# A change to a kernel

A Trainium2 kernel in raw Bass. Each change is traced through the code before it is run; then its result is given, and at the end why.

## The inputs

From the reference program:

~~~python
D_MODEL = 1024
BATCH = 1
SEQ = 512
DEPTH = 1
POOL_WIDTH = D_MODEL // 2
POOL_WINDOWS = (2, 4, 8, 16)
N_POOL_GROUPS = len(POOL_WINDOWS)
POOL_GROUP = POOL_WIDTH // N_POOL_GROUPS
HEAD_DIM = 64
N_HEADS = (D_MODEL // 2) // HEAD_DIM
N_KV = 2
HEADS_PER_KV = N_HEADS // N_KV
Q_WIDTH = N_HEADS * HEAD_DIM
KV_WIDTH = N_KV * HEAD_DIM
CMP_STRIDE = 16
CMP_BLOCK = 2 * CMP_STRIDE
CMP_HIDDEN = 4 * HEAD_DIM
SLC_BLOCK = 64
N_SELECT = 16
WINDOW = 512
Q_BLOCK = SLC_BLOCK
ALIBI_MAX = 8.0
MIX_SIZES = (POOL_WIDTH, Q_WIDTH, KV_WIDTH, KV_WIDTH, KV_WIDTH, KV_WIDTH, KV_WIDTH, KV_WIDTH, 3 * N_HEADS, 2 * D_MODEL)
MIX_IN = sum(MIX_SIZES)
V_SLOTS = (3, 5, 7)
D_FF = 2816
ALPHA = (2.0 * DEPTH) ** 0.25
BETA = (8.0 * DEPTH) ** -0.25
LN_EPS = 1e-5
NEG = -1e30
FORCE = 1e9
kernel_name = 'hybrid_pool_nsa_macaron_block'
~~~

The reference program's inputs, by name, type and shape:

~~~text
x: float32 [1, 512, 1024]
c: float32 [1, 1024]
ln_in_g: float32 [1024]
ln_in_b: float32 [1024]
w_ada: float32 [1, 1024, 9216]
b_ada: float32 [1, 9216]
ffn1_w_in: float32 [1, 1024, 5632]
ffn1_w_out: float32 [1, 2816, 1024]
ln1_g: float32 [1, 1024]
ln1_b: float32 [1, 1024]
w_mix_in: float32 [1, 1024, 3864]
pool_w: float32 [1, 4, 128, 128]
pool_scale: float32 [1, 512]
cmp_pos_k: float32 [1, 32, 64]
cmp_k_w1: float32 [1, 2048, 256]
cmp_k_w2: float32 [1, 256, 64]
cmp_pos_v: float32 [1, 32, 64]
cmp_v_w1: float32 [1, 2048, 256]
cmp_v_w2: float32 [1, 256, 64]
w_branch_a: float32 [1, 512, 1024]
w_branch_b: float32 [1, 512, 1024]
w_mix_out: float32 [1, 1024, 1024]
ln2_g: float32 [1, 1024]
ln2_b: float32 [1, 1024]
ffn2_w_in: float32 [1, 1024, 5632]
ffn2_w_out: float32 [1, 2816, 1024]
ln3_g: float32 [1, 1024]
ln3_b: float32 [1, 1024]
~~~

## The kernel

This version passes the check below. Parts that the changes do not touch are left out, as marked.

~~~python
import math
from contextlib import ExitStack
import numpy as np
import concourse.bass as bass
from concourse import mybir
F32 = mybir.dt.float32
F32R = mybir.dt.float32r
ALU = mybir.AluOpType
ACT = mybir.ActivationFunctionType
AX = mybir.AxisListType
P = 128
D = 1024
T = 512
KT = D // P
TT = T // P
F = 2816
FT = F // P
HEADS, HEAD = 8, 64
GROUPS = 2
HPG = HEADS // GROUPS
STRIDE = 16
N_CMP = T // STRIDE - 1
CPAD = 32
HID_T = 2
PAIRS = 16
WINDOWS = (2, 4, 8, 16)
NEG = -1e30
EPS = 1e-5
ALPHA = 2.0 ** 0.25
GELU_A, GELU_B = math.sqrt(2.0 / math.pi), 0.044715
OUT_SPLIT = (8, 7, 7)
IN_PANELS = 2 * FT
OUT_PANELS = 3 * KT
MIX = ["kc", "vc", "u0", "u1", "u2", "u3", "gate", "q0", "q1", "q2", "q3", "kslc", "kwin",
       "vslc", "poolw", "vwin"]
MIX8 = [n for n in MIX if n != "poolw"]
MIX_BANK = {n: i if i < 8 else i % 2 for i, n in enumerate(MIX8)}
B_FFN1 = 0
B_MIX = B_FFN1 + IN_PANELS + OUT_PANELS
B_BRANCH = B_MIX + len(MIX)
B_MIXOUT = B_BRANCH + 3 * KT
B_FFN2 = B_MIXOUT + KT
N_PANELS = B_FFN2 + IN_PANELS + OUT_PANELS
assert B_MIX % 4 == 0 and B_FFN2 % 4 == 0
C_BADA, C_LNG, C_LNB, C_PSCALE, C_C = 0, 72, 104, 136, 140
N_COLS = 148
LNS = 4
P_OFF = [0, 128, 384, 768]
P_LEN = 1280
PAIR_UNITS = [(j, br) for j in range(HPG) for br in range(2)]
NPU = len(PAIR_UNITS)
TURNS = [(0, (0, 1)), (1, (0, 1)), (3, (0,)), (3, (1,)), (2, (0,)), (2, (1,))]
TURN_BANK = [4, 5, 7]
PT_T = 3 * P
PT_LEN = 13 * P
O_BANK = 6
FIRST = 6
HALF = T // 2
GROUP = 4
LATE = {1: [7], 2: [5, 6, 7]}
GROUP_BANK = {1: [0, 1, 2, 3], 2: [2, 3, 4, 5]}
SUM_BANK = 6
ROW_BANK = {1: [7, 5], 2: [7, 1]}
LOW_BANK = {1: 4, 2: 0}
SUMS_AT, ROWS_AT = (4, 1), (13, 5)
# ... lines 66 to 70 left out
LOW_DVE = [[0, 5], [0]]
LOW_POOL = [[k for k in range(KT) if k not in LOW_DVE[h]] for h in range(2)]
FIRST_LOADS = [("a", 0), ("p", 0), ("a", 1), ("p", 1), ("a", 2), ("a", 3), ("p", 2), ("a", 4), ("a", 5), ("p", 3),
               ("a", 6), ("a", 7), ("p", 4), ("p", 5), ("p", 6)]
FIRST_SPLITS = [[1], [2], [3], [4], [], [5], [6], []]
AHEAD = 2
WARM, WARM_AGAIN = 10, 5
TOKEN_ACT = [1, 3]
LAST_ACT = [0, 2, 4, 6]
SBUF_BASE = 16512
O_X = SBUF_BASE
O_HHI = O_X + 4 * KT * T
O_HLO = O_HHI + 4 * KT * T
O_RAW = O_HLO + 4 * KT * T
O_WHI = O_RAW + 2 * 4096
O_WLO = O_WHI + 4 * 4096
O_ADARAW = O_WLO + 4 * 4096
O_ACC = O_ADARAW + 3 * 2048
O_SCR = O_ACC + 3 * 4096
O_REGION = O_SCR + 4 * 2048
O_CONST = O_REGION + 2 * FT * 4 * T
MORE_LOADS = {B_MIX: 1, B_MIX + 1: 1, B_MIX + 2: 1, B_MIX + 3: 1,
              B_FFN2: 2, B_FFN2 + 1: 1, B_FFN2 + 2: 2, B_FFN2 + 3: 1, B_FFN2 + 4: 3, B_FFN2 + 5: 3}
def loads_of(p):
    return p // 2 + 1 + sum(n for q, n in MORE_LOADS.items() if q <= p and (p - q) % 2 == 0)
def late_loads(base, odd):
    return base // 2 + 1 + sum(n for q, n in MORE_LOADS.items() if q < base + 6 and (q - odd) % 2 == 0)
def part(h):
    return slice(HALF * h, HALF * h + HALF)
def low_ready(L, h, k):
    if k in LOW_DVE[h]:
        return "dve", len(LOW_DVE[0] + LOW_DVE[1]) * (L - 1) + len(LOW_DVE[0]) * h + LOW_DVE[h].index(k) + 1
    return "pool", len(LOW_POOL[0] + LOW_POOL[1]) * (L - 1) + len(LOW_POOL[0]) * h + LOW_POOL[h].index(k) + 1
def need(eng, sem, value):
    if not isinstance(value, int) or value > 0:
        eng.wait_ge(sem, value)
def build(nc, xT, cols, ada_w, ada1, ffn_in, ffn_out, mix_w, pool_w, branch_w, mixout_w,
          w1, w2, pos, ident_in, dist_in, cbias_in, cmask_in, icnt_in, out):
    with ExitStack() as ctx:
        def at(name, shape, offset, dt=F32):
            return nc.alloc_sbuf_tensor_at(name, shape, dt, offset=offset)
        ctx.enter_context(nc.sbuf_tensor("whole", [P, 53200], F32))
        X = at("X", [P, KT, T], O_X)
# ... lines 114 to 121 left out
        hh = at("hh", [P, KT, T], O_ADARAW)
        hbuf = at("hbuf", [P, KT, T], O_REGION + 20480)
        act_hi = at("act_hi", [P, FT, T], O_REGION, F32R)
        act_lo = at("act_lo", [P, FT, T], O_REGION + FT * 2048, F32R)
        ada_first = [at(f"ada_first{k}", [P, KT, 2 * P], O_REGION + (8192 * k if k < 2 else 20480 + 8192 * k))
                     for k in range(KT)]
        R = O_REGION
        cpad = at("cpad", [P, KT, 32], R + 86016)
        arow = at("arow", [P, KT, 2 * P], O_ACC)
        sqsum = at("sqsum", [P, T], R + 16384)
        pick = at("pick", [P, 2], R + 89088)
        first_b = at("first_b", [P, 8], R + 89600)
        qT = at("qT", [P, 4, T], R)
        kT = at("kT", [P, 2, T], R + 8192)
        V = at("V", [P, 2, TT, P], R + 12288)
# ... lines 137 to 139 left out
        PT = at("PT", [P, 2, 2, PT_LEN], O_ADARAW)
# ... lines 141 to 149 left out
        G = at("G", [P, TT, 24], R + 55808)
# ... lines 151 to 164 left out
        ident = at("ident", [P, P], o)
        ones = at("ones", [P, P], o + 512)
        VC = at("VC", [P, P], o + 1024)
        colv = at("colv", [P, N_COLS], o + 1536)
# ... lines 169 to 179 left out
        psum = ctx.enter_context(nc.psum_tensor("psum", [P, 8, T], F32))
        def bank(n, w=T):
            return psum[:, n, 0:w]
        def sem(name):
            return ctx.enter_context(nc.semaphore(name))
# ... lines 185 to 187 left out
        x_landed = [sem(f"x_landed{i}") for i in range(4)]
        ident_landed = sem("ident_landed")
        const_landed = sem("const_landed")
        cols_landed = sem("cols_landed")
        mixc_landed = sem("mixc_landed")
        out_stored = sem("out_stored")
        split_hi = sem("split_hi")
        split_done = sem("split_done")
        panels_used = sem("panels_used")
        memset_done = sem("memset_done")
        c_tanh = sem("c_tanh")
        ada_used = sem("ada_used")
        ada_acc_start = sem("ada_acc_start")
        ada_cols = sem("ada_cols")
        ada_taken = sem("ada_taken")
        dve_chain = sem("dve_chain")
        act_chain = sem("act_chain")
        s_added = sem("s_added")
        q_added = sem("q_added")
        sq_done = sem("sq_done")
        x_squared = sem("x_squared")
        h0_made = sem("h0_made")
        h0_hi = sem("h0_hi")
        stats_ready = sem("stats_ready")
        stats_small = sem("stats_small")
        rows_ready = sem("rows_ready")
        rows_copied = sem("rows_copied")
        pick_made = sem("pick_made")
        cpad_made = sem("cpad_made")
        x_summed = sem("x_summed")
        x_sums_taken = sem("x_sums_taken")
        x_stats = sem("x_stats")
        first_rows = sem("first_rows")
        first_rows_taken = sem("first_rows_taken")
        first_cols = sem("first_cols")
        first_mod = sem("first_mod")
        last_columns = sem("last_columns")
        sq_last = sem("sq_last")
        q_last = sem("q_last")
        tokens_turned = sem("tokens_turned")
        shift_made = sem("shift_made")
        tokens_act = sem("tokens_act")
        tokens_dve = sem("tokens_dve")
# ... lines 231 to 301 left out
        ADA_BASE = {1: 0, "mix": 48, 2: 96}
        N_ADA = {1: 6, "mix": 6, 2: 2}
        ADA_CHUNK = {1: 2, "mix": 5, 2: 8}
        ADA_SLOT = {1: [0, 0, 0], "mix": [16, 16, 16], 2: [32, 32, 32]}
        def ada_slot_count(phase, step, q):
            per = 2 if N_ADA[phase] == 6 else 1
            return ADA_SLOT[phase][q % 3] + per * step + q // 3 + 1
        def in_base(n):
            return B_FFN1 if n == 1 else B_FFN2
        def chunk_base(n):
            return 0 if n == 1 else FT
        @block.sync
        def _(sp):
            def panel(p, src, width=1024, slot=None):
                need(sp, split_done, p - 1)
                sp.dma_start(raw[:, slot, 0:width], src).then_inc(raw_landed[slot], 16)
            def ada_unit(phase, step, q):
                u = ADA_BASE[phase] + N_ADA[phase] * step + q
                need(sp, ada_used, u - (2 if N_ADA[phase] == 6 else 1))
                col = (ADA_CHUNK[phase] + q // 2) * 1024 + (q % 2) * 512
                sp.dma_start(ada_raw[:, q % 3, :], ada_w[step, :, col:col + 512]).then_inc(
                    ada_landed[q % 3], 16)
            def feed_forward(n):
                base = in_base(n)
                def step(it, with_ada, with_panels=True):
                    for j in range(4):
                        c = 2 * it + 2 + j // 2
                        if with_panels:
                            panel(base + 4 * it + 4 + j, ffn_in[n - 1, c, j % 2, :, :], slot=j % 2)
                        if with_ada:
                            per = N_ADA[n]
                            for q in ([0, 1], [2], [3, 4], [5])[j]:
                                if q < per:
                                    ada_unit(n, it, q)
# ... lines 336 to 402 left out
            def branch_panel(i):
                m, j = divmod(i, 3)
                if m < KT:
                    src = branch_w[m, :, :] if j == 2 else mix_w[k8 + 2 * m + j, :, :]
                    panel(B_BRANCH + i, src, slot=(B_BRANCH + i) % 2)
# ... lines 408 to 427 left out
        def _(gp):
            gp.memset(ones[:, :], 1.0).then_inc(memset_done, 1)
            gp.memset(cpad[:, :, :], 0.0).then_inc(memset_done, 1)
            gp.memset(inv[:, 0:2], 0.5 / D)
            gp.memset(inv[:, 2:4], 1.0 / D).then_inc(memset_done, 1)
            def split(p, slot):
                gp.wait_ge(split_hi, p + 1)
                gp.tensor_tensor(w_lo[:, slot, :], raw[:, slot % 2, :], w_hi[:, slot, :].bitcast(F32),
                                 ALU.subtract).then_inc(split_done, 1)
# ... lines 437 to 449 left out
            def alibi(j, heads=(0, 1)):
                if j >= 2:
                    gp.wait_ge(shifted, 16 * (j - 1))
                if j == 1:
                    gp.wait_ge(v_turned, 2)
                for hd in heads:
                    gp.tensor_scalar(abias[j % 2][:, hd, :], dist[:, :], 2.0 ** -(HPG * hd + j + 1), None,
                                     ALU.mult).then_inc(bias_made, 1)
            def normalize(u):
                for t in range(TT - 1):
                    gp.wait_ge(scales_made, 3 * u + 1 + t // 2)
                    for hd in range(2):
                        n = 8 * u + 2 * t + hd
                        pr = Pr[:, u % 2, hd, P_OFF[t]:P_OFF[t] + P * (t + 1)]
                        gp.tensor_scalar(pr, pr, pscl[:, n:n + 1], None, ALU.mult).then_inc(probs_pool, 1)
            def low(L, h, m):
                gp.wait_ge(h_hi_done, 8 + 16 * (L - 1) + 8 * h + m + 1)
                gp.tensor_tensor(h_lo[:, m, part(h)], hh[:, m, part(h)], h_hi[:, m, part(h)].bitcast(F32),
                                 ALU.subtract).then_inc(h_low_pool, 1)
# ... lines 469 to 496 left out
        def _(pe):
            def product(o_, wslot, kk, xh, xl, first, last):
                ws = slice(kk * P, (kk + 1) * P)
                pe.matmul(o_, w_hi[:, wslot, ws], xh, start=first, stop=False)
                pe.matmul(o_, w_hi[:, wslot, ws], xl, start=False, stop=False)
                return pe.matmul(o_, w_lo[:, wslot, ws], xh, start=False, stop=last)
            def panel_over_h(p, wslot, b, h_wait=None):
                pe.wait_ge(split_done, p + 1)
                for k in range(KT):
                    if h_wait is not None:
                        pe.wait_ge(h_split, h_wait + k + 1)
                    ins = product(bank(b), wslot, k, h_hi[:, k, :], h_lo[:, k, :], k == 0, k == KT - 1)
                ins.then_inc(panels_used, 1)
            def turn_modulation(s, b, taken):
                need(pe, ada_taken, taken)
                for m in range(8):
                    ins = pe.transpose(psum[:, b + m // 4, (m % 4) * P:(m % 4) * P + P],
                                       acc[:, s, m * P:(m + 1) * P], ident[:, :])
                ins.then_inc(ada_cols, 1)
            def first_modulation_rows(k):
                b = 6 + k % 2
                pe.wait_ge(ada0_landed[k], 16)
                if k == 0:
                    pe.wait_ge(cpad_made, 1)
                if k >= 2:
                    pe.wait_ge(first_mod, k - 1)
                for r in range(KT):
                    q = r % 4
                    ins = pe.matmul(psum[32 * q:32 * q + 32, b, 0:2 * P], cpad[:, r, :],
                                    ada_first[k][:, r, :], start=(r < 4), stop=(r >= 4))
                ins.then_inc(first_rows, 1)
            def first_modulation_cols(k):
                b = 6 + k % 2
                pe.wait_ge(first_rows_taken, k + 1)
                for i in range(2):
                    ins = pe.matmul(psum[:, b, 2 * P + 2 * i:2 * P + 2 * i + 2], arow[:, k, P * i:P * i + P],
                                    ones[:, 0:2], start=True, stop=True)
                ins.then_inc(first_cols, 1)
            def first_norm():
                for m in range(KT):
                    if m % 2 == 0:
                        pe.wait_ge(x_landed[m // 2], 16)
                    q = 32 * (m % 2)
                    pe.matmul(psum[q:q + 32, 0, :], ones[:, 0:32], X[:, m, :], start=(m < 2), stop=(m >= 6))
                    pe.wait_ge(x_squared if m % 2 else sq_done, m // 2 + 1)
                    ins = pe.matmul(psum[64 + q:96 + q, 0, :], ones[:, 0:32], hbuf[:, m, :],
                                    start=(m < 2), stop=(m >= 6))
                ins.then_inc(x_summed, 1)
            def first_norm_columns():
                pe.wait_ge(pick_made, 5)
                pe.wait_ge(x_sums_taken, 1)
                for t in range(TT):
                    ins = pe.matmul(psum[:, 1, 2 * t:2 * t + 2], sqsum[:, t * P:(t + 1) * P], pick[:, :],
                                    start=True, stop=True)
                ins.then_inc(x_stats, 1)
            def first_norm_row(i):
                pe.wait_ge(stats_small, i + 1)
                for t in range(TT):
                    ins = pe.matmul(psum[:, 2 + i, t * P:(t + 1) * P], st[:, (0, 5)[i], t:t + 1].broadcast_to([P, P]),
                                    ident[:, :], start=True, stop=True)
                ins.then_inc(rows_ready, 1)
            def last_norm():
                def columns(b, col, src, tiles=range(TT)):
                    for t in tiles:
                        ins = pe.matmul(psum[:, b, col + 2 * t:col + 2 * t + 2], src[:, t * P:(t + 1) * P], inv[:, 2:4],
                                        start=True, stop=True)
                    return ins
                def turn(t, tiles):
                    for m in tiles:
                        ins = pe.transpose(psum[:, 2 * t + m // 4, (m % 4) * P:(m % 4) * P + P],
                                           X[:, m, t * P:(t + 1) * P], ident[:, :])
                    return ins
                pe.wait_ge(s_added, S0[3] + 6)
                columns(6, 0, scr[:, 0, :]).then_inc(stats_ready, 1)
# ... lines 571 to 575 left out
                for half in range(2):
                    for t in range(TT):
                        if half == 0 and t == 3:
                            pe.wait_ge(var_done, 6)
                        turn(t, range(4 * half, 4 * half + 4)).then_inc(tokens_turned, 1)
# ... lines 581 to 589 left out
            def turned_sums(L, h):
                late = len(LATE[L])
                for i, added in enumerate((sum_half, q_half)):
                    pe.wait_ge(added, ZH0[L] + late * (h + 1))
                    for t in range(2):
                        to = HALF * i + P * t
                        ins = pe.transpose(psum[:, SUM_BANK, to:to + P], scr[:, i, HALF * h + P * t:HALF * h + P * t + P],
                                           ident[:, :])
                ins.then_inc(stats_ready, 1)
            def rows(L, h):
                pe.wait_ge(stats_small, 2 * L + h + 1)
                for i in range(2):
                    for t in range(2):
                        to = HALF * i + P * t
                        ins = pe.transpose(psum[:, ROW_BANK[L][h], to:to + P],
                                           st[:, (7, 6)[i], 2 * h + t:2 * h + t + 1].broadcast_to([P, P]), ident[:, :])
                ins.then_inc(rows_ready, 1)
            def beside(L, h, step):
                if step == SUMS_AT[h]:
                    turned_sums(L, h)
                if step == ROWS_AT[h]:
                    rows(L, h)
            def group(L):
                p0 = (B_MIX, B_FFN2)[L - 1]
                for h in range(2):
                    for k in range(KT):
# ... lines 616 to 618 left out
                        else:
                            pe.wait_ge(h_low_pool, count)
                        if h == 0 and k % 2 == 0:
                            pe.wait_ge(split_done, p0 + k // 2 + 1)
                        for m in range(GROUP):
                            ins = product(psum[:, GROUP_BANK[L][m], part(h)], k // 2, GROUP * (k % 2) + m,
                                          h_hi[:, k, part(h)], h_lo[:, k, part(h)], k == 0, k == KT - 1)
                        if h == 1 and k % 2 == 1:
                            ins.then_inc(panels_used, 1)
                        if h == 0:
                            beside(L, 1, k)
            def feed_forward(n):
                base, cb = in_base(n), chunk_base(n)
                def chunk(it, c2, b, taken=None):
                    c = 2 * it + c2
                    need(pe, hidden_made, cb + c - 1 if taken is None else taken)
                    for gu in range(2):
                        panel_over_h(base + 2 * c + gu, 2 * c2 + gu, b + gu)
                if n == 1:
                    for i in range(FIRST * KT):
                        k, m = divmod(i, FIRST)
                        if m == 0:
                            pe.wait_ge(h_split, k + 1)
                        if m == 1 and k + 1 < KT:
                            first_modulation_cols(k + 1)
                            if k + AHEAD < KT:
                                first_modulation_rows(k + AHEAD)
                        if i in (2, 3):
                            pe.wait_ge(rows_copied, i - 1)
                        if i % 8 == 0:
                            pe.wait_ge(split_done, base + i // 8 + 1)
                        ins = product(bank(m), (i // 8) % 4, i % 8, h_hi[:, k, :], h_lo[:, k, :], k == 0, k == KT - 1)
                        if i % 8 == 7:
                            ins.then_inc(panels_used, 1)
                    chunk(1, 1, 6, 0)
                    chunk(2, 0, 0, cb + 1)
                    chunk(2, 1, 2, cb + 2)
                else:
                    group(2)
                    pe.wait_ge(xhat_done, 40)
                    for k in range(KT):
                        if k % 4 == 0:
                            pe.wait_ge(split_done, base + GROUP + k // 4 + 1)
                        for gu in range(2):
                            ins = product(bank(gu), k // 4, 2 * (k % 4) + gu, h_hi[:, k, :], h_lo[:, k, :],
                                          k == 0, k == KT - 1)
                        if k % 4 == 3:
                            ins.then_inc(panels_used, 1)
# ... lines 667 to 676 left out
                def out_tiles(it):
                    for m4 in range(3 if it == 1 and n == 1 else 4):
                        m = 4 * it + m4
                        if it == 0 and m4 < N_ADA[n] // 2:
                            turn_modulation(m4, 6, ada0 + m4)
                        if not isinstance(it, int) or m >= 2:
                            pe.wait_ge(z_done, zb + m - 1)
                        k = 0
                        for j, kn in enumerate(OUT_SPLIT):
                            i = 3 * m4 + j
                            pe.wait_ge(split_done, ob + 12 * it + i + 1)
                            if it == 0 and m4 == 0:
                                pe.wait_ge(act_split, cb + k + kn)
                            for kk in range(kn):
# ... lines 691 to 697 left out
                if n == 1:
                    for h in range(2):
                        pe.wait_ge(z_done, 6 + h)
                        k = 0
                        for j, kn in enumerate(OUT_SPLIT):
                            if h == 0:
                                pe.wait_ge(split_done, ob + 21 + j + 1)
                            for kk in range(kn):
                                ins = product(psum[:, 5 - h, part(h)], 1 + j, kk, act_hi[:, k, part(h)],
                                              act_lo[:, k, part(h)], k == 0, k == FT - 1)
                                if h == 1 and kk == kn - 1:
                                    ins.then_inc(panels_used, 1)
                                elif k == FT - 1:
# ... lines 711 to 717 left out
            for i in range(WARM):
                pe.matmul(psum[:, 7, 0:P], ones[:, :], ones[:, :], start=True, stop=True)
            first_norm()
            first_norm_columns()
            first_modulation_rows(0)
            pe.wait_ge(ident_landed, 16)
            first_norm_row(0)
            first_modulation_cols(0)
            first_norm_row(1)
            first_modulation_rows(1)
            for i in range(WARM_AGAIN):
                pe.matmul(psum[:, 1, 0:P], ones[:, :], ones[:, :], start=True, stop=True)
            feed_forward(1)
            pidx = {name: B_MIX + i for i, name in enumerate(MIX)}
            def k8_panel(name):
                n = MIX8.index(name)
                if name in ("q1", "q2"):
                    pe.wait_ge(kv_blocks, 4 if name == "q1" else 8)
                elif n > KT:
                    pe.wait_ge(act_evac, n - 3)
                elif name == "u3":
                    pe.wait_ge(xhat_done, 24)
                p = pidx[name]
                panel_over_h(p, p % 4, MIX_BANK[name])
# ... lines 742 to 790 left out
            def score(u, t):
                j, br = PAIR_UNITS[u]
                w = P * (t + 1)
                if u:
                    b = 2 * (t % 2)
                    pe.wait_ge(shifted, 2 * (4 * u + t - 1))
                    if u == 1 and t == 0:
                        pe.wait_ge(act_evac, MIX8.index("vwin") - 1)
                    if u == 1 and t == 1:
                        pe.wait_ge(v_taken, 2)
                else:
# ... lines 802 to 842 left out
            def turn(u, i):
# ... lines 844 to 846 left out
                else:
                    pe.wait_ge(probs_dve, 2 * u + heads[-1] + 1)
                if u == 0 and i < 2:
                    pe.wait_ge(cmp_PT_taken, i + 1)
                elif u == 0 and i == 2:
                    pe.wait_ge(poolout_split, 4)
                elif i in (0, 5):
# ... lines 854 to 863 left out
            def weigh(u):
# ... lines 865 to 874 left out
                for kt in (3, 0, 1, 2):
                    if kt == 0:
                        pe.wait_ge(turned_act, 4 * u + 4)
                    for hd in range(2):
# ... lines 879 to 885 left out
                        ins = pe.matmul(psum[halves[hd], O_BANK, kt * P:T].rearrange("p (t c) -> p t c", c=P),
                                        V[:, br, kt, halves[hd]], pt,
                                        start=False, stop=(br == 1 and kt == TT - 2))
                ins.then_inc(o_made, 1)
            for s in range(1, NPU + 1):
# ... lines 891 to 943 left out
            for h in range(2):
                for i, m in enumerate(LATE[2]):
                    p = B_MIXOUT + m
                    if h == 0 and i < 2:
                        pe.wait_ge(z_done, Z0[2] + m - 1)
                    else:
# ... lines 950 to 961 left out
        def _(act):
            chain = [0]
            def link(ins):
                chain[0] += 1
                ins.then_inc(act_chain, 1)
                act.wait_ge(act_chain, chain[0])
            def split(p, slot, filled):
                act.wait_ge(raw_landed[slot % 2], 16 * filled)
                need(act, panels_used, p - 3)
                act.activation(w_hi[:, slot, :], raw[:, slot % 2, :], ACT.Copy).then_inc(split_hi, 1)
            todo = [0]
            def split_before(used):
                while todo[0] < min(used + 3, N_PANELS):
                    p = todo[0]
                    split(p, p % 4, loads_of(p))
                    todo[0] += 1
            def wait_used(used):
                split_before(used)
                act.wait_ge(panels_used, used)
            def square(L, m):
                act.wait_ge(z_done, Z0[L] + m + 1)
                if m >= 2:
                    act.wait_ge(q_added, QA0[L] + max(m - 2, 1))
                act.activation(scr[:, 2 + m % 2, :], X[:, m, :], ACT.Square).then_inc(sq_done, 1)
            def first_row(k):
                act.wait_ge(first_rows, k + 1)
                act.activation(arow[:, k, :], psum[:, 6 + k % 2, 0:2 * P],
                               ACT.Copy).then_inc(first_rows_taken, 1)
            def norm():
                act.wait_ge(var_done, 1)
                act.activation(psum[:, 1, 24:28], psum[:, 1, 20:24], ACT.Sqrt).then_inc(std_done, 1)
                first_row(0)
                split(0, 0, 1)
                def make_h(m):
                    act.wait_ge(xhat_done, m + 1)
                    act.wait_ge(first_mod, m + 1)
                    act.activation(hbuf[:, m, :], X[:, m, :], ACT.Identity,
                                   bias=mod[:, 1, m:m + 1], scale=mod[:, 0, m:m + 1]).then_inc(h_made, 1)
                def make_hi(m):
                    act.wait_ge(h_made, m)
                    act.activation(h_hi[:, m, :], hbuf[:, m, :], ACT.Copy).then_inc(h_hi_done, 1)
                act.wait_ge(scaled, 1)
                act.activation(scr[:, 2, :], bank(2), ACT.Copy).then_inc(rows_copied, 1)
                act.wait_ge(first_mod, 1)
                for h in range(2):
                    act.wait_ge(h0_made, h + 1)
                    act.activation(h_hi[:, 0, part(h)], psum[:, 4 + h, part(h)], ACT.Identity,
                                   bias=mod[:, 1, 0:1]).then_inc(h_hi_done if h else h0_hi, 1)
                first_row(1)
                act.wait_ge(xhat_done, 1)
                act.activation(scr[:, 3, :], bank(3), ACT.Copy).then_inc(rows_copied, 1)
                todo[0] = 1
                for m in range(KT):
                    for p in FIRST_SPLITS[m]:
                        split(p, p % 4, loads_of(p))
                        todo[0] += 1
                    if m + 1 < KT:
                        make_h(m + 1)
                        make_hi(m + 1)
                    if m + AHEAD < KT:
                        first_row(m + AHEAD)
                act.wait_ge(mod_ready, 1)
                for m in range(KT):
                    scale_x(0, m)
            def scale_x(L, m):
                act.wait_ge(xhat_done, (8, 24, 40)[L] if L else m + 1)
                act.activation(X[:, m, :], X[:, m, :], ACT.Identity,
                               bias=mod[:, 3, m:m + 1], scale=mod[:, 2, m:m + 1]).then_inc(x_scaled, 1)
            def square_half(L, i, h):
                m = LATE[L][i]
                n = ZH0[L] + len(LATE[L]) * h + i
                act.wait_ge(z_half, n + 1)
                if m < KT - 1:
                    act.wait_ge(q_added, QA0[L] + m - 2)
                to = psum[:, ROW_BANK[L][h], 0:HALF] if m == KT - 1 else scr[:, 2 + m % 2, part(h)]
                act.activation(to, X[:, m, part(h)], ACT.Square).then_inc(sq_half, 1)
            def norm_halves(L):
                p0 = (B_MIX, B_FFN2)[L - 1]
                late = len(LATE[L])
                def root(h):
                    act.wait_ge(var_done, 2 * L + h)
                    act.activation(psum[:, ROW_BANK[L][h], 10:12], psum[:, ROW_BANK[L][h], 8:10],
                                   ACT.Sqrt).then_inc(std_done, 1)
                def make_first(h):
                    act.wait_ge(xhat_done, 8 + 16 * (L - 1) + 8 * h + 1)
                    act.activation(h_hi[:, 0, part(h)], X[:, 0, part(h)], ACT.Identity,
                                   bias=mod[:, 1, 0:1], scale=mod[:, 0, 0:1]).then_inc(h_hi_done, 1)
                def make(h, m):
                    act.wait_ge(xhat_done, 8 + 16 * (L - 1) + 8 * h + m + 1)
                    to = psum[:, LOW_BANK[L], 0:HALF] if m in LOW_DVE[h] else hh[:, m, part(h)]
                    act.activation(to, X[:, m, part(h)], ACT.Identity,
                                   bias=mod[:, 1, m:m + 1], scale=mod[:, 0, m:m + 1]).then_inc(h_made, 1)
                    act.wait_ge(h_made, 7 + 14 * (L - 1) + 7 * h + m)
                    act.activation(h_hi[:, m, part(h)], to, ACT.Copy).then_inc(h_hi_done, 1)
                for i in range(late):
                    square_half(L, i, 0)
# ... lines 1058 to 1111 left out
            def feed_forward(n):
                base, cb = in_base(n), chunk_base(n)
                def chunk(it, c2, b=None):
                    c = 2 * it + c2
                    if not (isinstance(c, int) and c == 0):
                        act.wait_ge(hidden_made, cb + c)
                        act.activation(act_hi[:, c - 1, :] if isinstance(c, int) else
                                       act_hi[:, bass.ds(c - 1, 1), :].rearrange("p o t -> p (o t)"),
                                       scr[:, 1 - c2, :], ACT.Copy).then_inc(act_hi_done, 1)
                    if b is None:
                        split(base + 2 * c + 3, (2 * c2 + 3) % 4, late_loads(base, 1) + c + 1)
# ... lines 1123 to 1153 left out
                act.wait_ge(hidden_made, cb + FT)
                act.activation(act_hi[:, FT - 1, :], scr[:, (FT - 1) % 2, :], ACT.Copy).then_inc(act_hi_done, 1)
            act.dma_start(colv[:, :], cols[:, :]).then_inc(cols_landed, 16)
            act.dma_start(ident[:, :], ident_in[:, :]).then_inc(ident_landed, 16)
# ... lines 1158 to 1160 left out
            for m in range(0, KT, 2):
                act.wait_ge(x_landed[m // 2], 16)
                act.activation(hbuf[:, m, :], X[:, m, :], ACT.Square).then_inc(sq_done, 1)
            norm()
            feed_forward(1)
# ... lines 1166 to 1171 left out
            def taken(name):
                return B_MIX + MIX.index(name) + 1
            def take_u(g):
                act.activation(pads[:, g % 2, 16:528], bank(2 + g), ACT.Copy).then_inc(act_evac, 1)
            def pool_high(g):
                act.wait_ge(pool_delta, g + 2)
                act.activation(pool_hi[:, g, :], pads[:, 2 + g % 2, 16:528], ACT.Copy).then_inc(pool_hi_done, 1)
            def take_q(j):
                wait_used(taken(f"q{j}"))
                act.activation(qT[:, j, :], bank(MIX_BANK[f"q{j}"]), ACT.Copy, scale=HEAD ** -0.5).then_inc(act_evac, 1)
            wait_used(B_MIX + GROUP)
            act.wait_ge(pool_delta, 1)
# ... lines 1184 to 1206 left out
            def take_k(br, name):
                wait_used(taken(name))
                act.activation(kT[:, br, :], bank(MIX_BANK[name]), ACT.Copy).then_inc(act_evac, 1)
            take_k(0, "kslc")
            act.wait_ge(cmp_shifted, 1)
            act.activation(Pc[:, :, :, 0:N_CMP], Pc[:, :, :, 0:N_CMP], ACT.Exp).then_inc(cmp_exp, 1)
            take_k(1, "kwin")
            def exp_head(u, t, hd):
                n = 8 * u + 2 * t + hd
                act.wait_ge(shifted, n + 1)
                pr = Pr[:, u % 2, hd, P_OFF[t]:P_OFF[t] + P * (t + 1)]
                act.activation(pr, pr, ACT.Exp, bias=nmax[:, n:n + 1], scale=-1.0,
                               accum_out=psumv[:, n:n + 1]).then_inc(exp_done, 1)
            def exps(u, t):
                exp_head(u, t, 0)
                exp_head(u, t, 1)
            def take_turned(u, i):
                if u >= 2:
                    act.wait_ge(o_made, u - 1)
                act.wait_ge(turned, 6 * u + i + 1)
                t, heads = TURNS[i]
                w = P * (t + 1)
                dst = PT[:, u % 2, heads[0]:heads[-1] + 1, PT_T * t:PT_T * t + w]
                src = bank(TURN_BANK[i % 3], w * len(heads)).rearrange("p (h c) -> p h c", c=w)
                act.activation(dst, src, ACT.Copy).then_inc(turned_act, 1)
            def take_heads(j):
                act.wait_ge(o_made, 2 * j + 2)
                act.activation(o_hi[:, j, :], bank(O_BANK), ACT.Copy).then_inc(o_hi_done, 1)
            for t in range(TT):
                exps(0, t)
            def take_v(v, name):
                act.wait_ge(panels_used, taken(name))
                act.activation(vT[:, v, :], bank(MIX_BANK[name]), ACT.Copy).then_inc(act_evac, 1)
            split_before(taken("vslc"))
            take_v(0, "vslc")
# ... lines 1242 to 1247 left out
            for g in range(GROUPS):
                act.wait_ge(cmp_PT, g + 1)
                act.activation(PcT[:, g, :], bank(4 + g), ACT.Copy).then_inc(cmp_PT_taken, 1)
            act.wait_ge(v_turned, 1)
            act.activation(V[:, 0, :, :].rearrange("p t c -> p (t c)"), bank(2), ACT.Copy).then_inc(v_taken, 1)
            for s in range(1, NPU + 1):
                if s < NPU:
# ... lines 1255 to 1270 left out
            for m in range(KT):
# ... lines 1272 to 1279 left out
                act.wait_ge(br_mixed, m + 1)
                act.activation(mixed_hi[:, m, :], tab[:, m % 2, 0, :], ACT.Copy).then_inc(br_hi, 1)
            act.preload_act_table(ACT.Sqrt)
            for m in range(LATE[2][0]):
# ... lines 1284 to 1295 left out
        def _(dve):
            chain = [0]
            def link(ins):
                chain[0] += 1
                ins.then_inc(dve_chain, 1)
                dve.wait_ge(dve_chain, chain[0])
            summed = [0]
            def sums(L, m):
                if m == 0 or m == KT - 1:
                    return
                if m > 1:
                    dve.wait_ge(s_added, summed[0])
                summed[0] += 1
                dve.wait_ge(z_done, Z0[L] + m + 1)
                a = X[:, 0, :] if m == 1 else scr[:, 0, :]
                dve.tensor_tensor(scr[:, 0, :], a, X[:, m, :], ALU.add).then_inc(s_added, 1)
            def squares(L, m):
                dve.wait_ge(sq_done, Q0[L] + m + 1)
                if m > 1:
                    dve.wait_ge(q_added, QA0[L] + m - 1)
                a = scr[:, 2, :] if m == 1 else scr[:, 1, :]
                dve.tensor_tensor(scr[:, 1, :], a, scr[:, 2 + m % 2, :], ALU.add).then_inc(q_added, 1)
            def modulation(b, chunk):
                for i in range(2):
                    ins = dve.tensor_reduce(colp[:, 4 * i:4 * i + 4],
                                            bank(b + i).rearrange("p (m c) -> p m c", c=P), AX.X, ALU.add)
                link(ins)
                dve.tensor_tensor(ada[:, 8 * chunk:8 * chunk + 8], colp[:, 0:8],
                                  colv[:, C_BADA + 8 * chunk:C_BADA + 8 * chunk + 8],
                                  ALU.add).then_inc(ada_taken, 1)
# ... lines 1326 to 1374 left out
            def late_bank(L, i, h):
                return 5 - h if L == 1 else (LATE[L][i] + h) % 2
            def late_part(L, i):
                m = LATE[L][i]
                dve.wait_ge(x_scaled, 8 * (L - 1) + m + 1)
                dve.wait_ge(s_added, summed[0])
                summed[0] += 1
                dve.tensor_tensor(scr[:, 0, :], scr[:, 0, :], X[:, m, :], ALU.add).then_inc(s_added, 1)
            def late_tile(L, i, h):
                late = LATE[L]
                m = late[i]
                if h == 0:
                    dve.wait_ge(half_made, (0, 0, 1)[L] + i + 1)
                else:
                    dve.wait_ge(panels_used, (0, B_MIX, B_FFN2)[L] - len(late) + i + 1)
                if h == 0 and i == 0:
                    dve.wait_ge(s_added, S0[L] + 7)
                dve.scalar_tensor_tensor(X[:, m, part(h)], psum[:, late_bank(L, i, h), part(h)], mod[:, 4, m:m + 1],
                                         X[:, m, part(h)], ALU.mult, ALU.add).then_inc(z_half, 1)
            def late_sum(L, i, h):
                if i:
                    dve.wait_ge(sum_half, ZH0[L] + len(LATE[L]) * h + i)
                m = LATE[L][i]
                dve.scalar_tensor_tensor(scr[:, 0, part(h)], psum[:, late_bank(L, i, h), part(h)], mod[:, 4, m:m + 1],
                                         scr[:, 0, part(h)], ALU.mult, ALU.add).then_inc(sum_half, 1)
            def late_square(L, i, h):
                n = ZH0[L] + len(LATE[L]) * h + i
                m = LATE[L][i]
                dve.wait_ge(sq_half, n + 1)
                if i:
                    dve.wait_ge(q_half, n)
                else:
                    dve.wait_ge(q_added, QA0[L] + LATE[L][0] - 1)
                src = psum[:, ROW_BANK[L][h], 0:HALF] if m == KT - 1 else scr[:, 2 + m % 2, part(h)]
                dve.tensor_tensor(scr[:, 1, part(h)], src, scr[:, 1, part(h)], ALU.add).then_inc(q_half, 1)
            def variance(L, h):
                ts = slice(2 * h, 2 * h + 2)
                stats = psum[:, ROW_BANK[L][h], 0:16]
                dve.wait_ge(stats_ready, 2 * (L - 1) + h + 1)
                dve.wait_ge(q_half, ZH0[L] + len(LATE[L]) * (h + 1))
                link(dve.tensor_reduce(stats[:, 0:4].rearrange("p (i t) -> p i t", i=2),
                                       bank(SUM_BANK).rearrange("p (i t c) -> p i t c", i=2, c=P), AX.X, ALU.add))
                link(dve.tensor_scalar(st[:, 7, ts], stats[:, 0:2], 1.0 / D, None, ALU.mult))
                link(dve.scalar_tensor_tensor(st[:, 2, ts], stats[:, 0:2], 1.0 / D, st[:, 7, ts], ALU.mult, ALU.mult))
                link(dve.scalar_tensor_tensor(stats[:, 6:8], stats[:, 2:4], 1.0 / D, st[:, 2, ts],
                                              ALU.mult, ALU.subtract))
                dve.tensor_scalar(stats[:, 8:10], stats[:, 6:8], 0.0, EPS, ALU.max, ALU.add).then_inc(var_done, 1)
            def factor(L, h):
                ts = slice(2 * h, 2 * h + 2)
                stats = psum[:, ROW_BANK[L][h], 0:16]
                dve.wait_ge(std_done, 2 * L + h)
                link(dve.reciprocal(st[:, 5, ts], stats[:, 10:12]))
                link(dve.tensor_tensor(stats[:, 12:14], stats[:, 8:10], st[:, 5, ts], ALU.mult))
                link(dve.tensor_tensor(stats[:, 14:16], stats[:, 12:14], st[:, 5, ts], ALU.mult))
                dve.scalar_tensor_tensor(st[:, 6, ts], stats[:, 14:16], 3.0, st[:, 5, ts], ALU.subtract,
                                         ALU.mult).then_inc(stats_small, 1)
            def normalize(L, h, m):
                n = 8 + 16 * (L - 1) + 8 * h + m + 1
                b = ROW_BANK[L][h]
                dve.wait_ge(rows_ready, 2 * L + h + 1)
                dve.tensor_tensor(X[:, m, part(h)], X[:, m, part(h)], psum[:, b, 0:HALF], ALU.subtract).then_inc(scaled, 1)
                dve.wait_ge(scaled, n)
                dve.tensor_tensor(X[:, m, part(h)], X[:, m, part(h)], psum[:, b, HALF:], ALU.mult).then_inc(xhat_done, 1)
            def first_h(L, h):
                dve.wait_ge(mod_ready, L + 1)
                dve.wait_ge(xhat_done, 8 + 16 * (L - 1) + 8 * h + 1)
                link(dve.tensor_scalar(psum[:, LOW_BANK[L] if h else SUM_BANK, 0:HALF], X[:, 0, part(h)],
                                       mod[:, 0, 0:1], mod[:, 1, 0:1], ALU.mult, ALU.add))
            def low(L, h, k):
                dve.wait_ge(h_hi_done, 8 + 16 * (L - 1) + 8 * h + k + 1)
                src = psum[:, SUM_BANK if k == 0 and h == 0 else LOW_BANK[L], 0:HALF]
                dve.tensor_tensor(h_lo[:, k, part(h)], src, h_hi[:, k, part(h)].bitcast(F32),
                                  ALU.subtract).then_inc(h_low_dve, 1)
# ... lines 1448 to 1510 left out
            def ada_unit(phase, step, q):
# ... lines 1512 to 1516 left out
                else:
                    sc = cact[:, bass.ds(step, 1)]
                if isinstance(step, int) and step == 0:
                    dve.tensor_scalar(a, ada_raw[:, q % 3, :], sc, None, ALU.mult).then_inc(ada_used, 1)
                else:
                    dve.wait_ge(ada_used, u - N_ADA[phase] + 1)
                    dve.scalar_tensor_tensor(a, ada_raw[:, q % 3, :], sc, a, ALU.mult, ALU.add).then_inc(ada_used, 1)
            def feed_forward(n):
                base, cb = in_base(n), chunk_base(n)
                def lo(c, b):
                    dve.wait_ge(act_hi_done, cb + c + 1)
                    if isinstance(c, int):
                        hi, lo_ = act_hi[:, c, :], act_lo[:, c, :]
                    else:
                        hi = act_hi[:, bass.ds(c, 1), :].rearrange("p o t -> p (o t)")
                        lo_ = act_lo[:, bass.ds(c, 1), :].rearrange("p o t -> p (o t)")
                    dve.tensor_tensor(lo_, scr[:, b, :], hi.bitcast(F32), ALU.subtract).then_inc(act_split, 1)
                def chunk(it, c2, with_ada, b=None):
                    c = 2 * it + c2
                    if not (isinstance(c, int) and c == 0):
                        lo(c - 1, 1 - c2)
                    dve.wait_ge(tanh_done, cb + c + 1)
# ... lines 1539 to 1547 left out
                    first = FIRST if n == 1 else GROUP
                    dve.wait_ge(panels_used, base + (first if b is not None and 2 * c < first else 2 * c + 2))
                    dve.tensor_tensor(scr[:, c2, :], scr[:, c2, :], bank(b0 + 1), ALU.mult).then_inc(hidden_made, 1)
                    if b is not None:
# ... lines 1552 to 1564 left out
            def residual(L, gate_chunk, factor, used):
# ... lines 1566 to 1569 left out
                for m in range(tiles):
# ... lines 1571 to 1587 left out
                    sums(L, m)
                    if L < 3 and 1 <= m <= len(LATE[L]):
                        late_part(L, m - 1)
                if L < 3:
                    squares(L, tiles - 1)
            dve.memset(pick[:, :], 0.0).then_inc(pick_made, 1)
            dve.wait_ge(pick_made, 1)
            for q in range(4):
                dve.memset(pick[32 * q:32 * q + 1, q // 2:q // 2 + 1], 1.0 / D).then_inc(pick_made, 1)
            dve.wait_ge(c_tanh, 1)
            link(dve.scalar_tensor_tensor(cact[:, :], cact[:, :], 1.0, colv[:, C_C:C_C + 8], ALU.add, ALU.mult))
            link(dve.tensor_scalar(cact[:, :], cact[:, :], 0.5, None, ALU.mult))
            dve.wait_ge(memset_done, 2)
            dve.tensor_copy(cpad[:, :, 0:1], cact[:, :].rearrange("p (r o) -> p r o", o=1)).then_inc(cpad_made, 1)
            g0, b0 = colv[:, C_LNG:C_LNG + 8], colv[:, C_LNB:C_LNB + 8]
            link(dve.tensor_scalar(first_b[:, :], colv[:, C_BADA + 8:C_BADA + 16], 1.0, None, ALU.add))
            link(dve.tensor_scalar(mod[:, 4, :], g0, -0.5, None, ALU.mult))
            dve.tensor_scalar(mod[:, 2, :], g0, -0.5 * ALPHA, None, ALU.mult)
            dve.tensor_scalar(mod[:, 3, :], b0, ALPHA, None, ALU.mult).then_inc(mod_ready, 1)
            for m in range(1, KT, 2):
                dve.wait_ge(x_landed[m // 2], 16)
                dve.tensor_tensor(hbuf[:, m, :], X[:, m, :], X[:, m, :], ALU.mult).then_inc(x_squared, 1)
            dve.wait_ge(x_summed, 1)
            dve.tensor_copy(sqsum[:, :], bank(0)).then_inc(x_sums_taken, 1)
            def first_columns(k):
                dve.wait_ge(first_cols, k + 1)
                shift_, scale_ = psum[:, 6 + k % 2, 2 * P:2 * P + 1], psum[:, 6 + k % 2, 2 * P + 2:2 * P + 3]
                link(dve.scalar_tensor_tensor(mod[:, 5, k:k + 1], scale_, first_b[:, k:k + 1], b0[:, k:k + 1],
                                              ALU.add, ALU.mult))
                dve.scalar_tensor_tensor(mod[:, 0, k:k + 1], scale_, first_b[:, k:k + 1], mod[:, 4, k:k + 1],
                                         ALU.add, ALU.mult)
                dve.scalar_tensor_tensor(mod[:, 1, k:k + 1], shift_, colv[:, C_BADA + k:C_BADA + k + 1],
                                         mod[:, 5, k:k + 1], ALU.add, ALU.add).then_inc(first_mod, 1)
            def first_low(L, k):
                dve.wait_ge(h_hi_done, 8 * L + k + 1)
                dve.tensor_tensor(h_lo[:, k, :], hbuf[:, k, :], h_hi[:, k, :].bitcast(F32),
                                  ALU.subtract).then_inc(h_split, 1)
            def first_tile(m):
                if m == 0:
                    dve.wait_ge(rows_ready, 1)
                else:
                    dve.wait_ge(rows_copied, 2)
                dve.tensor_tensor(X[:, m, :], X[:, m, :], scr[:, 2, :] if m else bank(2),
                                  ALU.subtract).then_inc(scaled, 1)
                if m == 0:
# ... lines 1633 to 1664 left out
            def taken(name):
                return B_MIX + MIX.index(name) + 1
# ... lines 1667 to 1744 left out
            def over_blocks(v):
                return v.rearrange("p (h o) -> p h o", o=1).broadcast_to([P, TT * HEADS, N_CMP])
# ... lines 1747 to 1777 left out
            def take_turned(u, i):
                if u >= 2:
                    dve.wait_ge(o_made, u - 1)
                dve.wait_ge(turned, 6 * u + i + 1)
                t, heads = TURNS[i]
                w = P * (t + 1)
                dst = PT[:, u % 2, heads[0]:heads[-1] + 1, PT_T * t:PT_T * t + w]
                src = bank(TURN_BANK[i % 3], w * len(heads)).rearrange("p (h c) -> p h c", c=w)
                dve.tensor_copy(dst, src).then_inc(turned_dve, 1)
            def take_heads(j):
                dve.wait_ge(o_hi_done, j + 1)
                dve.tensor_tensor(o_lo[:, j, :], bank(O_BANK), o_hi[:, j, :].bitcast(F32),
                                  ALU.subtract).then_inc(o_split, 1)
# ... lines 1791 to 1809 left out
            for s in range(1, NPU + 2):
# ... lines 1811 to 1814 left out
                if s < NPU:
                    shift(s, 1)
                if s >= 3 and s % 2:
                    take_heads((s - 3) // 2)
                if s <= NPU:
# ... lines 1820 to 1828 left out
            def mixed_lo_part(m):
                dve.wait_ge(br_hi, m + 1)
                dve.tensor_tensor(mixed_lo[:, m, :], tab[:, m % 2, 0, :], mixed_hi[:, m, :].bitcast(F32),
                                  ALU.subtract).then_inc(br_split, 1)
# ... lines 1833 to 1852 left out
def _tiles(w):
    K, N = w.shape
    return np.ascontiguousarray(w.reshape(K // P, P, N // P, P).transpose(2, 1, 0, 3)).reshape(N // P, P, K)
# ... lines 1856 to 1884 left out
def kernel(**inputs):
# ... lines 1886 to 1888 left out
    def column(v):
        return v.reshape(-1, P).T
# ... lines 1891 to 1898 left out
    def ffn_in(w):
        panels = np.stack([_tiles(w[:, :F]), _tiles(w[:, F:])], axis=1).reshape(2 * FT, P, KT, P)
        first = panels[:FIRST].transpose(2, 0, 1, 3).reshape(FIRST, KT, P, P).transpose(0, 2, 1, 3)
        return np.concatenate([first, panels[FIRST:]]).reshape(FT, 2, P, D)
# ... lines 1903 to 1918 left out
    ins = {}
    for name in arrays:
        arrays[name] = np.ascontiguousarray(arrays[name])
        ins[name] = nc.dram_tensor(f"in_{name}", arrays[name].shape, F32, kind="ExternalInput").ap()
    out = nc.dram_tensor("out_0", (KT, P, T), F32, kind="ExternalOutput").ap()
# ... lines 1924 to 1929 left out
~~~

## The check

Each version is built for the chip and then run in the instruction-level simulator with its race detector on. The run must end, and the outputs must be finite and agree with the reference within bounds. A version can fail by a data race, a semaphore race, a deadlock, NaN or inf, wrong values, a read of memory that it has not written, or a refusal by the build. The simulator fills memory that was never written with NaN and refuses most reads of bytes that still belong to an earlier tile.

## Change 1, to the kernel above

~~~diff
--- before.py
+++ after.py
@@ -206,6 +206,7 @@
         q_added = sem("q_added")
         sq_done = sem("sq_done")
         x_squared = sem("x_squared")
+        x_sums_act = sem("x_sums_act")
         h0_made = sem("h0_made")
         h0_hi = sem("h0_hi")
         stats_ready = sem("stats_ready")
@@ -537,15 +538,21 @@
                     if m % 2 == 0:
                         pe.wait_ge(x_landed[m // 2], 16)
                     q = 32 * (m % 2)
-                    pe.matmul(psum[q:q + 32, 0, :], ones[:, 0:32], X[:, m, :], start=(m < 2), stop=(m >= 6))
+                    for h in range(2):
+                        pe.matmul(psum[q:q + 32, 4 * h, part(h)], ones[:, 0:32], X[:, m, part(h)],
+                                  start=(m < 2), stop=(m >= 6))
                     pe.wait_ge(x_squared if m % 2 else sq_done, m // 2 + 1)
-                    ins = pe.matmul(psum[64 + q:96 + q, 0, :], ones[:, 0:32], hbuf[:, m, :],
-                                    start=(m < 2), stop=(m >= 6))
-                ins.then_inc(x_summed, 1)
+                    for h in range(2):
+                        ins = pe.matmul(psum[64 + q:96 + q, 4 * h, part(h)], ones[:, 0:32], hbuf[:, m, part(h)],
+                                        start=(m < 2), stop=(m >= 6))
+                        if m == KT - 1:
+                            ins.then_inc(x_summed, 1)
             def first_norm_columns():
                 pe.wait_ge(pick_made, 5)
                 pe.wait_ge(x_sums_taken, 1)
                 for t in range(TT):
+                    if t == 2:
+                        pe.wait_ge(x_sums_act, 1)
                     ins = pe.matmul(psum[:, 1, 2 * t:2 * t + 2], sqsum[:, t * P:(t + 1) * P], pick[:, :],
                                     start=True, stop=True)
                 ins.then_inc(x_stats, 1)
@@ -641,8 +648,8 @@
                             pe.wait_ge(h_split, k + 1)
                         if m == 1 and k + 1 < KT:
                             first_modulation_cols(k + 1)
-                            if k + AHEAD < KT:
-                                first_modulation_rows(k + AHEAD)
+                        if m == (1 if k else 3) and k + AHEAD < KT:
+                            first_modulation_rows(k + AHEAD)
                         if i in (2, 3):
                             pe.wait_ge(rows_copied, i - 1)
                         if i % 8 == 0:
@@ -988,6 +995,8 @@
                 act.activation(arow[:, k, :], psum[:, 6 + k % 2, 0:2 * P],
                                ACT.Copy).then_inc(first_rows_taken, 1)
             def norm():
+                act.wait_ge(x_summed, 2)
+                act.activation(sqsum[:, part(1)], psum[:, 4, part(1)], ACT.Copy).then_inc(x_sums_act, 1)
                 act.wait_ge(var_done, 1)
                 act.activation(psum[:, 1, 24:28], psum[:, 1, 20:24], ACT.Sqrt).then_inc(std_done, 1)
                 first_row(0)
@@ -1608,7 +1617,7 @@
                 dve.wait_ge(x_landed[m // 2], 16)
                 dve.tensor_tensor(hbuf[:, m, :], X[:, m, :], X[:, m, :], ALU.mult).then_inc(x_squared, 1)
             dve.wait_ge(x_summed, 1)
-            dve.tensor_copy(sqsum[:, :], bank(0)).then_inc(x_sums_taken, 1)
+            dve.tensor_copy(sqsum[:, part(0)], psum[:, 0, part(0)]).then_inc(x_sums_taken, 1)
             def first_columns(k):
                 dve.wait_ge(first_cols, k + 1)
                 shift_, scale_ = psum[:, 6 + k % 2, 2 * P:2 * P + 1], psum[:, 6 + k % 2, 2 * P + 2:2 * P + 3]
~~~

### Trace

1. The hunks, in order.
   - New semaphore `x_sums_act`.
   - `first_norm`: each full-width matmul into bank 0 becomes two of 256 columns, `part(0)` into bank 0 and `part(1)` into bank 4 (`4 * h`). `x_summed` now goes up once for each half at m = 7.
   - `first_norm_columns`: an added wait on `x_sums_act` at t = 2.
   - `feed_forward(1)`: for k = 0, `first_modulation_rows(2)` moves from m = 1 to m = 3.
   - ACT `norm`: waits `x_summed` 2, copies `psum[:, 4, part(1)]` into `sqsum[:, part(1)]`, raises `x_sums_act`.
   - DVE: its copy shrinks to `part(0)` of bank 0.

2. `first_norm`, accumulation flags. At m = 0, q = 0, the sum matmuls go to partitions 0-31 of bank 0 columns 0-255 and of bank 4 columns 256-511, both with start. The square matmuls go to partitions 64-95. At m = 1, q = 32, partitions 32-63 and 96-127 start. At m = 2 the flags are start=False on quadrants 0 and 2.
   Could one half's start clear the other half's bits? The Trainium skill's PSUM page gives the cleared region as one 2 KiB bank times the written quadrants. The halves lie in different banks, and the four groups in a bank lie in different quadrants, so each bank-quadrant pair sees exactly one start. At m = 6 and 7 `stop` is set, and the sums are complete: quadrants 0 and 2 hold even m, 1 and 3 odd m.

3. Operand shapes: the stationary is `ones[:, 0:32]`, the moving operand `X[:, m, part(h)]` is [128, 256], and the output is [32, 256] fp32 starting at partition 0, 32, 64 or 96. The output is 1 KiB inside one bank. `part` is a module function and `h` is bound by the new loop. All legal.

4. `x_summed`. The h = 0 matmul of m = 7 brings it to 1, the h = 1 matmul to 2. DVE waits for 1 and reads bank 0 columns 0-255; ACT waits for 2 and reads bank 4 columns 256-511.
   Can value 1 come from the wrong increment? Both are on TensorE, whose matmuls start and complete in program order according to the skill's tensor page, so 1 always means the h = 0 one. Every earlier write to bank 0, including the sums of m = 7 issued before the squares, is done by then. While DVE reads bank 0, the one PE matmul of `first_norm` still possible writes bank 4, so the banks differ.

5. Does ACT reach its new wait without a cycle? ACT first performs squares for m = 0, 2, 4, 6, each raising `sq_done`, then enters `norm()`. PE needs `sq_done` up to 4, `x_squared` up to 4, and `x_landed`. DVE raises `x_squared` in its odd-m loop before its own `x_summed` wait. None of these needs ACT past its squares. Then PE at t = 2 waits for `x_sums_act`, raised by a copy that needs only `x_summed` 2, already issued by PE. The following ACT wait, `var_done` 1, lies behind `x_stats` and so behind the copy, in the right direction. No cycle.

6. `sqsum` bytes. It lies at R + 16384 to R + 18432. `ada_first` 0 and 1 fill R to R + 16384, `hbuf` starts at R + 20480, and `ada_first[2]` at R + 36864. So nothing loaded early overlaps it. DVE writes columns 0-255 and ACT columns 256-511. PE reads t = 0, 1 (columns 0-255) after `x_sums_taken` 1, and t = 2, 3 (columns 256-511) after `x_sums_act` 1. No column is read unwritten. The full 128 partitions are written, and `pick` selects rows 0, 32, 64, 96. The value is an ACT Copy from fp32 to fp32, as numerically plain as DVE's.

7. Who else touches bank 4 early? The warm-up uses bank 7, the columns bank 1, the rows banks 2 and 3, the modulation banks 6 and 7. ACT later reads `psum[:, 4 + h, part(h)]` after `h0_made`, so bank 4 columns 0-255 get the first h tile from code in the left-out part of `first_tile`.
   Can that write collide with ACT's new read? `first_tile(0)` begins with `rows_ready` 1. That is raised after `stats_small` 1, which follows the statistics that need `x_stats`, raised after PE passed `x_sums_act`. The chain from ACT's copy through PE to DVE is complete. The product matmul i = 4 into bank 4 waits for `h_split` 1, later still.

8. Bank 0 for product i = 0: DVE's read of `part(0)` raised `x_sums_taken`, which PE waited for before the columns. That closes the reuse.

9. Moved rows. k = 0, before: i = 1 cols(1), rows(2). Now: i = 1 runs cols(1) and its product; i = 2 waits `rows_copied` 1; at i = 3 rows(2) runs and then `rows_copied` 2 is waited for. For k = 1, m = 1 gives cols(2) then rows(3), as before; k = 5 gives rows(7); k = 6 gives cols(7) only, since 6 + 2 is not below 8. Every rows(k) still appears once and before its cols.
   Does anything before i = 3 need rows(2)? ACT's order is copy of bank 2 (`rows_copied` 1), the first h, `first_row(1)`, copy of bank 3 (`rows_copied` 2), split 1, `make_h(1)`, `make_hi(1)`, then `first_row(2)`. The consumer `first_row(2)`, waiting for `first_rows` 3, comes after both `rows_copied` increments, so i = 2 and i = 3 cannot be blocked by it.

10. Bank 6 for rows(2): the wait `first_mod` ≥ 1 shows that DVE finished `first_columns(0)`, which reads bank 6; that in turn followed cols(0), behind ACT's read in `first_row(0)`. Running later only loosens this. Could DVE need `first_mod` 3 before i = 3? `first_mod` 3 needs cols(2) at k = 1, i = 7, and PE there needs `h_split` 2, whose tile m = 1 uses `first_mod` 2 from cols(1) at i = 1. The order of production stands. The middle of `first_tile` is left out, but its visible dependencies do not involve rows(2) earlier.

11. Other neighbours. `first_norm_row(0)` and the warm-again matmuls in bank 1 keep their waits. ACT's copy reads bank 4 while PE may run the first two columns in bank 1 and DVE read bank 0: three different banks. The added semaphore is one more; the total cannot be formed since lines are omitted.

12. Weighing. Nothing found breaks the order, the flags or the bytes. The riskiest new access is ACT's read of bank 4 against the later h0 write there and the PE read of its half of `sqsum`; `pe.wait_ge(x_sums_act, 1)` at t = 2 closes both, through `x_stats`. The remaining doubt rests on hidden users of bank 4 or `x_summed`. The forecast is that the version passes.

Verdict before the run: it passes the check (chance of passing: 90 in 100).

### Result

The version passed the check. It also gave the right result on a Trainium2 chip.

## Why change 1 passed

A near version deadlocked:

~~~text
DeadlockException: Deadlock detected!
simulate(): machine quiescent with 44 timeline(s) still parked — deadlock:
  core 0 I-1200: parked on SemWait { wait: SyncWait { sync_type: semaphore, id: 135, ant_name: Some("sq_done"), wait_mode: sem_ge_imm, wait_value: Some(1), wait_reg: None }, receive_overhead_ns: 29 }
  core 0 I-134: parked on SemWait { wait: SyncWait { sync_type: semaphore, id: 123, ant_name: Some("split_done"), wait_mode: sem_ge_imm, wait_value: Some(1), wait_reg: None }, receive_overhead_ns: 0 }
[cut]
~~~

From that version to this one:

~~~diff
--- before.py
+++ after.py
@@ -991,6 +991,4 @@
                     act.wait_ge(q_added, QA0[L] + max(m - 2, 1))
                 act.activation(scr[:, 2 + m % 2, :], X[:, m, :], ACT.Square).then_inc(sq_done, 1)
-            act.wait_ge(x_summed, 2)
-            act.activation(sqsum[:, part(1)], psum[:, 4, part(1)], ACT.Copy).then_inc(x_sums_act, 1)
             def first_row(k):
                 act.wait_ge(first_rows, k + 1)
@@ -998,4 +996,6 @@
                                ACT.Copy).then_inc(first_rows_taken, 1)
             def norm():
+                act.wait_ge(x_summed, 2)
+                act.activation(sqsum[:, part(1)], psum[:, 4, part(1)], ACT.Copy).then_inc(x_sums_act, 1)
                 act.wait_ge(var_done, 1)
                 act.activation(psum[:, 1, 24:28], psum[:, 1, 20:24], ACT.Sqrt).then_inc(std_done, 1)
~~~

The riskiest spot is where ACT takes its new wait. PE raises `x_summed` only in `ins.then_inc(x_summed, 1)` at m = KT - 1. Before its first square matmul, at m = 0, PE must pass `pe.wait_ge(x_squared if m % 2 else sq_done, m // 2 + 1)`, which is `sq_done` 1. ACT raises `sq_done` in its loop `for m in range(0, KT, 2)`, and only then calls `norm()`. With `act.wait_ge(x_summed, 2)` as the first line of `norm()`, all four squares are issued first and no cycle exists.

The near version has the same two lines between `def square` and `def first_row`, in the ACT body itself and outside any nested function. They therefore run when the ACT body starts, before the squares and before the `act.dma_start` loads. ACT waits for `x_summed` 2 and PE for `sq_done` 1: each needs the other. The message shows `sq_done` with `wait_value: Some(1)`, likely PE's wait. The other printed entry, `split_done` 1, is likely SP's `need(sp, split_done, p - 1)` for panel 2, which depends on ACT's `split`. ACT's own entry is likely in the cut part. The rule comes from the code: an engine's stream is in order, so a wait must not precede an increment it depends on.

After that, `pe.wait_ge(x_sums_act, 1)` at t = 2 orders ACT's half of `sqsum` before PE reads it.

The trace in hindsight. Step 5 decided it: it followed ACT through its four squares before `norm()` and found no cycle, which is the very order the near version broke. Step 7 relied on left-out lines of `first_tile` for the write to bank 4 and on left-out statistics between `x_stats` and `stats_small`; step 10 also leaned on the hidden middle of `first_tile`. Step 11 could not total the semaphores. The pass settles in the simulator that these hidden parts raise no race or deadlock and that the build accepts the extra semaphore; the chip run gave the right result.

To carry over. When a reduction's evacuation is split so that a second engine waits for the producer's count, check that this wait stands after every increment by which that engine feeds the same producer and on which that count depends. Statements between nested function definitions run at that point in the engine's stream.
